# A change to a kernel

A Trainium2 kernel in raw Bass. Each change is traced through the code before it is run; then its result is given, and at the end why.

## The inputs

From the reference program:

~~~python
D_MODEL = 1024
BATCH = 1
SEQ = 512
DEPTH = 2
MEM_LEN = 256
ROPE_THETA = 10000.0
EPS = 1e-6
Q_BLOCK = 128
MAX_POS_OFFSET = 4096
DIFF_HEADS = 8
DIFF_HEAD_DIM = 64
DIFF_V_DIM = 2 * DIFF_HEAD_DIM
DIFF_QK_W = DIFF_HEADS * 2 * DIFF_HEAD_DIM
DIFF_V_W = DIFF_HEADS * DIFF_V_DIM
MLA_HEADS = 8
MLA_Q_LORA = 384
MLA_KV_LORA = 256
MLA_NOPE_DIM = 64
MLA_ROPE_DIM = 32
MLA_V_DIM = 64
MLA_QK_DIM = MLA_NOPE_DIM + MLA_ROPE_DIM
MLA_V_W = MLA_HEADS * MLA_V_DIM
CROSS_HEADS = 4
CROSS_HEAD_DIM = 128
CROSS_W = CROSS_HEADS * CROSS_HEAD_DIM
N_BRANCHES = 3
D_FF = 4 * D_MODEL
IN_SIZES = (DIFF_QK_W, DIFF_QK_W, DIFF_V_W, MLA_Q_LORA, MLA_KV_LORA + MLA_ROPE_DIM, CROSS_W, N_BRANCHES * D_MODEL)
IN_WIDTH = sum(IN_SIZES)
D_MIX = D_MODEL
W_GROUP = D_MIX // 4
HEAD_DIM = 64
ROT_DIM = HEAD_DIM // 4
ROPE_THETA_2 = 500000.0
DSA_HEADS = W_GROUP // HEAD_DIM
IDX_HEADS = 8
IDX_DIM = 32
IDX_ROT = IDX_DIM // 4
DSA_TOPK = 256
NSA_HEADS = W_GROUP // HEAD_DIM
CMP_LEN = 32
def setup_inputs(seed=0):
    out = dict(first_inputs(seed))
    for name, value in second_inputs(seed + 1).items():
        if name != "x":
            out[name + "_2"] = value
    return out
def setup_inputs(seed=0):
    import zlib
    import numpy as np
    out = dict(_drawn_inputs(seed))
    spreads = {}
    factors = {'g_mix': 4.753,
     'b_gate': 8.0,
     'diff_q_gain': 8.0,
     'diff_k_gain': 7.863,
     'diff_lambda': 3.702,
     'diff_out_gain': 7.744,
     'mla_qa_gain': 8.0,
     'mla_kva_gain': 8.0,
     'mla_q_gain': 8.0,
     'mla_k_gain': 8.0,
     'mem_gain': 8.0,
     'cross_q_gain': 8.0,
     'cross_k_gain': 8.0,
     'g_mlp': 2.876,
     'pe_cmp_2': 64.0,
     'norm_w_2': 4.89,
     'w_cmp_k_2': 8.0,
     'w_cmp_v_2': 3.893,
     'pool_scale_2': 8.0}
    for name, (base, spread) in spreads.items():
        noise = np.random.default_rng([zlib.crc32(name.encode()), seed]).standard_normal(out[name].shape)
        drawn = base * np.exp(spread * noise) if base else spread * noise
        out[name] = __import__('jax').numpy.asarray(drawn.astype(out[name].dtype))
    for name, factor in factors.items():
        out[name] = (out[name] * factor).astype(out[name].dtype)
    return out
~~~

## The kernel

This version passes the check below. Parts that the changes do not touch are left out, as marked.

~~~python
from contextlib import ExitStack
import math
import numpy as np
import concourse.bass as bass
from concourse import mybir
F32 = mybir.dt.float32
BF16 = mybir.dt.bfloat16
F32R = mybir.dt.float32r
I32 = mybir.dt.int32
ALU = mybir.AluOpType
ACT = mybir.ActivationFunctionType
AX = mybir.AxisListType
P = 128
SEQ, D, DEPTH, MEM = 512, 1024, 2, 256
TT = SEQ // P
KC = D // P
W512 = 512
EPS = 1e-6
NEG = -1e30
MARK = -3e38
DH, DHD = 8, 64
MH, MQK, MNOPE, MROPE, MV = 8, 96, 64, 32, 64
QLORA, KVLORA = 384, 256
CH, CHD = 4, 128
FF = 4 * D
C_DQ, C_DV, C_LAT, C_XQ, C_GATE = 0, 2048, 3072, 3744, 4256
LATW = QLORA + KVLORA + MROPE
HD2, IH, ID, TOPK = 64, 8, 32, 128
NCMP, CLEN, CSTR = 31, 32, 16
ROT, IROT = 16, 8
A_Q, A_K, A_V, A_QI, A_KI, A_WI = 0, 256, 320, 384, 640, 672
A_W = 680
Z_AGATE, Z_B, Z_BGATE, Z_C = 680, 936, 1588, 1844
B_Q, B_KC, B_VC, B_KS, B_VS, B_KW, B_VW, B_G = 0, 256, 320, 384, 448, 512, 576, 640
B_W = 652
SLOTS = 4
PARTS = 2
def slabs_of(groups):
    return [(name, k) for name, g in groups.items() if g.get("w") is not None for k in range(g["chunks"])]
class Order:
    def __init__(self, groups):
        self.groups = groups
        self.names = list(groups)
    def index(self, name):
        return self.names.index(name)
    def emptied(self, name):
        upto = self.names[:self.index(name) + 1]
        return (sum(self.groups[n]["by"] == "act" for n in upto),
                sum(self.groups[n]["by"] == "dve" for n in upto))
def program(nc, io, out):
    ctx = ExitStack()
    with ctx:
        def sb(name, shape, dt=F32):
            return ctx.enter_context(nc.sbuf_tensor(name, shape, dt))
        def sem(name):
            return ctx.enter_context(nc.semaphore(name))
        m = {}
        for name, floats in (("arena", 80 * 256), ("outs", 32 * 256)):
            m[name] = sb(name, [P, floats])
            m[name + "_at"] = nc.sbuf_base - 4 * floats
        m |= {
            "x": sb("x_res", [P, TT, D]),
            "ht": [sb(f"h_feature_major_{n}", [P, KC, SEQ], F32R) for n in ("high", "low")],
            "ring": sb("weight_ring", [P, SLOTS, W512]),
            "parts": sb("weight_parts", [P, PARTS, 2, W512], F32R),
            "zero": sb("zero", [P, 1]),
            "probs": sb("probs", [P, 2, 2, W512]),
            "probs_t": sb("probs_key_major", [P, 2, 2, W512]),
            "ident": sb("ident", [P, P]),
            "ident16": sb("ident16", [P, P], BF16),
            "causal16": sb("causal16", [P, P], BF16),
            "causal": sb("causal", [P, P]),
            "cmp16": sb("cmp_mask16", [P, TT, NCMP], BF16),
            "rope": sb("rope_tables", [P, TT, 96]),
            "small": sb("small", [P, 2304]),
            "negmax": sb("negmax", [P, 4, 2]),
            "rowsum": sb("rowsum", [P, 8, 2]),
            "recip": sb("recip", [P, 8, 2]),
        }
        assert m["arena_at"] % 32 == 0
        for name, where, at, chunks, width in (("memt", "arena_at", 0, KC, MEM), ("ot", "arena_at", 0, 16, SEQ),
                                               ("ut", "arena_at", 0, 16, SEQ), ("latt", "outs_at", 1024, 5, SEQ),
                                               ("mrg", "outs_at", 0, KC, SEQ)):
            m[name] = [nc.alloc_sbuf_tensor_at(f"{name}_{part}", [P, chunks, width], F32R,
                                               offset=m[where] + 4 * (at + k * chunks * width))
                       for k, part in enumerate(("high", "low"))]
        m["ps"] = ctx.enter_context(nc.psum_tensor("ps", [P, 8, W512], F32))
        loaded, tables, angles, sines, stored = (sem(n) for n in (
            "inputs_loaded", "tables_built", "angles_ready", "sines_ready", "output_stored"))
        prologue(nc, io, m, loaded, tables, angles, sines)
        one = {n: sem(n) for n in LAYER_SEMS}
        one["slab_landed"] = [sem(f"slab_landed{i}") for i in range(SLOTS)]
        layer_sems = range(one["slab_high"].num, one["slab_landed"][-1].num + 1)
        assert len(layer_sems) == len(LAYER_SEMS) + SLOTS
        with nc.Fori(0, DEPTH) as layer:
            block_one(nc, io, m, one, layer)
            nc.gpsimd.sem_clear(layer_sems)
            nc.all_engine_barrier()
        with nc.Fori(0, DEPTH) as layer:
            block_two(nc, io, m, one, layer)
            nc.gpsimd.sem_clear(layer_sems)
            nc.all_engine_barrier()
        epilogue(nc, io, m, out, loaded, tables, angles, sines, stored)
def prologue(nc, io, m, loaded, tables, angles, sines):
    small, rope = m["small"], m["rope"]
    pos_i = small[:, 0:TT].bitcast(I32)
    pos_f = small[:, TT:2 * TT]
    freq = small[:, 16:64]
    ang = small[:, 64:256].rearrange("p (t f) -> p t f", t=TT)
    turns = small[:, 256:448].rearrange("p (t f) -> p t f", t=TT)
    red = small[:, 448:832].rearrange("p (t f) -> p t f", t=TT)
    masks = small[:, 832:832 + P + TT * NCMP]
    C1 = 6.28125
    C2 = float(np.float32(2 * math.pi - C1))
    C3 = float(np.float32(2 * math.pi - C1 - C2))
    MAGIC = 1.5 * 2 ** 23
    PI = float(np.nextafter(np.float32(math.pi), np.float32(0)))
    with nc.Block() as block:
        @block.sync
        def _(sp):
            sp.dma_start(m["x"][:], io["x"].rearrange("a (t p) d -> p (a t) d", p=P)).then_inc(loaded, 16)
            sp.dma_start(m["ident"][:], io["c_ident"]).then_inc(loaded, 16)
            sp.dma_start(masks, io["c_masks"]).then_inc(loaded, 16)
            sp.dma_start(freq, io["c_freq"].partition_broadcast(P)).then_inc(loaded, 16)
            with nc.allow_non_contiguous_dma("positions, four bytes each"):
                sp.dma_start(pos_i, io["positions"].rearrange("a (t p) -> p (a t)", p=P)).then_inc(loaded, 16)
        @block.vector
        def _(dve):
            v = nc.vector
            dve.wait_ge(loaded, 5 * 16)
            v.memset(m["zero"][:], 0.0)
            v.tensor_copy(m["ident16"][:], m["ident"][:])
            v.tensor_copy(m["causal"][:], masks[:, 0:P])
            v.tensor_copy(m["causal16"][:], masks[:, 0:P])
            v.tensor_copy(m["cmp16"][:], masks[:, P:].rearrange("p (t n) -> p t n", t=TT))
            v.tensor_copy(pos_f, pos_i)
            v.drain()
            v.tensor_tensor(ang, pos_f.unsqueeze(2).broadcast_to([P, TT, 48]),
                            freq.unsqueeze(1).broadcast_to([P, TT, 48]), ALU.mult)
            v.drain()
            for k, shift in ((0, 0.25), (1, 0.0)):
                r = red[:, :, 48 * k:48 * (k + 1)]
                v.tensor_scalar(turns, ang, 1 / (2 * math.pi), shift, ALU.mult, ALU.add)
                v.drain()
                v.tensor_scalar(turns, turns, MAGIC, None, ALU.add)
                v.drain()
                v.tensor_scalar(turns, turns, MAGIC, None, ALU.subtract)
                v.drain()
                for i, c in enumerate((C1, C2, C3)):
                    v.scalar_tensor_tensor(r, turns, -c, ang if i == 0 else r, ALU.mult, ALU.add)
                    v.drain()
                if k == 0:
                    v.tensor_scalar(r, r, math.pi / 2, None, ALU.add)
                    v.drain()
                last = v.tensor_scalar(r, r, PI, -PI, ALU.min, ALU.max)
                v.drain()
            last = v.tensor_copy(small[:, 0:1], small[:, 1:2])
            last.then_inc(angles, 1)
        @block.scalar
        def _(act):
            act.wait_ge(angles, 1)
            nc.scalar.activation(rope[:], red, ACT.Sin).then_inc(sines, 1)
LAYER_SEMS = (
    "slab_high", "slab_split",
    "parts_free",
    "high_written",
    "banks_full",
    "act_emptied", "dve_emptied",
    "squares", "squares_used",
    "mean_squares", "roots",
    "small_loaded", "mem_loaded", "lam_dots", "lam_exps",
    "mem_normed", "h_normed", "cross_normed", "latent_normed", "diff_roped", "mla_roped",
    "outs_ready", "gated", "merging_done", "merged_high", "merged",
    "scores", "maxed", "exped", "turned", "turned_copied", "weighted", "finished",
    "index_scores", "index_relu", "index_added",
    "a_ready", "b_ready", "blocks_ready", "cmp_done", "cmp_ready", "chosen", "feature_done", "pooled",
    "w_small", "head_padded", "zeros", "h_normed_act", "row_scaled", "row_squares", "x_added",
)
class Layer:
    def __init__(self, nc, m, s, groups, layer):
        self.nc, self.m, self.s, self.groups, self.layer = nc, m, s, groups, layer
        self.order = Order(groups)
        self.slabs = slabs_of(groups)
        self.slab_at = {key: n for n, key in enumerate(self.slabs)}
        self.done = []
        self.highs = 0
    def banks(self, name):
        k = self.order.index(name) % 2
        return self.m["ps"][:, 4 * k:4 * k + 4, :]
    def load_slabs(self, sp):
        for n, (name, k) in enumerate(self.slabs):
            g = self.groups[name]
            if n >= SLOTS:
                sp.wait_ge(self.s["slab_split"], n - SLOTS + 1)
            c0, width = g["cols"]
            r0 = g.get("row0", 0) + k * P
            src = g["w"][bass.ds(self.layer, 1), r0:r0 + P, c0:c0 + width]
            sp.dma_start(self.m["ring"][:, n % SLOTS, 0:width],
                         src.rearrange("a p n -> (a p) n")).then_inc(self.s["slab_landed"][n % SLOTS], 16)
    def split_slabs(self, pool, between=None):
        for n, (name, k) in enumerate(self.slabs):
            if between and k == 0 and name in between:
                between[name]()
            width = self.groups[name]["cols"][1]
            raw = self.m["ring"][:, n % SLOTS, 0:width]
            high, low = (self.m["parts"][:, n % PARTS, j, 0:width] for j in range(2))
            pool.wait_ge(self.s["slab_landed"][n % SLOTS], 16 * (n // SLOTS + 1))
            if n >= PARTS:
                old, k_old = self.slabs[n - PARTS]
                if k_old == self.groups[old]["chunks"] - 1:
                    pool.wait_ge(self.s["banks_full"], self.order.index(old) + 1)
                else:
                    ended = sum(c < self.groups[x]["chunks"] - 1 for x, c in self.slabs[:n - PARTS + 1])
                    pool.wait_ge(self.s["parts_free"], ended)
            self.nc.gpsimd.tensor_tensor(high, raw, self.m["zero"][:].broadcast_to([P, width]),
                                         ALU.add).then_inc(self.s["slab_high"], 1)
            pool.wait_ge(self.s["slab_high"], n + 1)
            self.nc.gpsimd.tensor_tensor(low, raw, high.bitcast(F32), ALU.subtract).then_inc(self.s["slab_split"], 1)
    def emptied(self, eng, name):
        a, d = self.order.emptied(name)
        if a:
            eng.wait_ge(self.s["act_emptied"], a)
        if d:
            eng.wait_ge(self.s["dve_emptied"], d)
    def begin(self, pe, name):
        i = self.order.index(name)
        assert i == len(self.done), name
        self.done.append(name)
        if i >= 2:
            self.emptied(pe, self.order.names[i - 2])
    def project(self, pe, name, act, before=None):
        self.begin(pe, name)
        g, banks, parts = self.groups[name], self.banks(name), self.m["parts"]
        width, chunks, at = g["cols"][1], g["chunks"], g.get("at", 0)
        for k in range(chunks):
            n = self.slab_at[name, k]
            if before and k in before:
                before[k]()
            pe.wait_ge(self.s["slab_split"], n + 1)
            w = [parts[:, n % PARTS, j, 0:width] for j in range(2)]
            h = [part[:, at + k, :] for part in act]
            tiles = g.get("tiles", TT) if g["major"] == "token" else width // P
            for t in range(tiles):
                cut = slice(t * P, (t + 1) * P)
                for i, (a, b) in enumerate(((0, 0), (0, 1), (1, 0))):
                    if g["major"] == "token":
                        out, lhs, rhs = banks[:, t, 0:width], h[a][:, cut], w[b]
                    else:
                        out, lhs, rhs = banks[:, t, :], w[a][:, cut], h[b]
                    last = self.nc.tensor.matmul(out, lhs, rhs, start=k == 0 and i == 0, stop=k == chunks - 1 and i == 2)
            last.then_inc(self.s["banks_full" if k == chunks - 1 else "parts_free"], 1)
    def turn(self, pe, name, tiles, per_bank=W512):
        self.begin(pe, name)
        banks = self.banks(name)
        for bank, col, src in tiles:
            width = src.shape[1]
            dst = banks[0:width, bank, col:col + P]
            if width == P:
                last = self.nc.tensor.transpose(dst, src, self.m["ident"][:])
            else:
                last = self.nc.tensor.matmul(dst, src, self.m["ident"][:], start=True, stop=True)
        last.then_inc(self.s["banks_full"], 1)
    def turn_rows(self, pe, names, rows, normed):
        for name in names:
            self.begin(pe, name)
        for t, (signal, count) in enumerate(normed):
            pe.wait_ge(self.s[signal], count)
            for k, name in enumerate(names):
                for c in range(4):
                    src = rows[:, t, (4 * k + c) * P:(4 * k + c + 1) * P]
                    last = pe.transpose(self.banks(name)[:, c, t * P:(t + 1) * P], src, self.m["ident"][:])
                if t == TT - 1:
                    last.then_inc(self.s["banks_full"], 1)
    def row_scales(self, dve, stat):
        v = self.nc.vector
        v.drain()
        v.tensor_scalar(stat, stat, 1.0 / D, EPS, ALU.mult, ALU.add).then_inc(self.s["mean_squares"], 1)
    def norm_even(self, dve, stat, roots, rows, dst):
        v = self.nc.vector
        dve.wait_ge(self.s["roots"], roots)
        v.reciprocal(stat, stat).then_inc(self.s["row_scaled"], 1)
        v.drain()
        for t in range(0, TT, 2):
            v.tensor_scalar(dst[:, t, :], rows[:, t, :], stat[:, t:t + 1], None, ALU.mult).then_inc(self.s["h_normed"], 1)
    def norm_odd(self, act, stat, times, rows, dst):
        act.wait_ge(self.s["row_scaled"], times)
        for t in range(1, TT, 2):
            self.nc.scalar.activation(dst[:, t, :], rows[:, t, :], ACT.Copy, scale=stat[:, t:t + 1]).then_inc(self.s["h_normed_act"], 1)
    def squares_odd(self, act, stat, rows, junk):
        for t in range(1, TT, 2):
            last = self.nc.scalar.activation(junk[:, t, :], rows[:, t, :], ACT.Square, accum_out=stat[:, t:t + 1])
        last.then_inc(self.s["row_squares"], 1)
    def full(self, eng, name):
        eng.wait_ge(self.s["banks_full"], self.order.index(name) + 1)
    def write_high(self, name, pieces):
        self.full(self.nc.scalar, name)
        for high, low, src, gain in pieces:
            last = self.nc.scalar.activation(high, src, ACT.Copy, scale=gain)
        last.then_inc(self.s["high_written"], 1)
    def write_low(self, name, pieces):
        self.highs += 1
        self.nc.vector.wait_ge(self.s["high_written"], self.highs)
        for high, low, src, gain in pieces:
            last = self.nc.vector.scalar_tensor_tensor(low, src, gain, high.bitcast(F32), ALU.mult, ALU.subtract)
        last.then_inc(self.s["dve_emptied"], 1)
class Attention:
    def __init__(self, nc, m, s, units):
        self.nc, self.m, self.s, self.units = nc, m, s, units
    def steps(self, lo, hi, *parts, between=None):
        for i in range(lo, hi + max(lag for lag, _ in parts)):
            for lag, step in parts:
                if lo <= i - lag < hi:
                    step(i - lag)
            if between and i in between:
                between[i]()
    def scores(self, u):
        pe, a = self.nc.tensor, self.units[u]
        if u >= 2:
            pe.wait_ge(self.s["exped"], u - 1)
        if "after" in a:
            pe.wait_ge(self.s[a["after"][0]], a["after"][1])
        for j in range(2):
            bank = self.m["ps"][:, 2 * (u % 2) + j, :]
            last = pe.matmul(bank[:, 0:a["n"]], a["q"][j], a["k"][j], start=True, stop=a["mask"] is None)
            if a["mask"] is not None:
                rhs, col = a["mask"]
                last = pe.matmul(bank[:, col:col + rhs.shape[1]], self.m["ident16"][:], rhs, start=False, stop=True)
        last.then_inc(self.s["scores"], 1)
    def turn(self, u):
        pe, a = self.nc.tensor, self.units[u]
        pe.wait_ge(self.s["exped"], u + 1)
        if u >= 1:
            pe.wait_ge(self.s["turned_copied"], u)
        for j in range(2):
            for kb in range(0, a["n"], P):
                src = self.m["probs"][:, u % 2, j, kb:min(kb + P, a["n"])]
                width = src.shape[1]
                dst = self.m["ps"][0:width, 4 + j, kb:kb + P]
                if width == P:
                    last = pe.transpose(dst, src, self.m["ident"][:])
                else:
                    last = pe.matmul(dst, src, self.m["ident"][:], start=True, stop=True)
        last.then_inc(self.s["turned"], 1)
    def weight(self, u):
        pe, a = self.nc.tensor, self.units[u]
        pe.wait_ge(self.s["turned_copied"], u + 1)
        if u >= 2:
            pe.wait_ge(self.s["finished"], u - 1)
        blocks, rows = max(1, a["n"] // P), min(P, a["n"])
        for j in range(2):
            for kb in range(blocks):
                last = pe.matmul(self.m["ps"][:, 6 + u % 2, j * P:(j + 1) * P],
                                 self.m["probs_t"][0:rows, u % 2, j, kb * P:(kb + 1) * P], a["v"][j](kb),
                                 start=kb == 0, stop=kb == blocks - 1)
        last.then_inc(self.s["weighted"], 1)
    def maximum(self, u):
        dve, a = self.nc.vector, self.units[u]
        dve.wait_ge(self.s["scores"], u + 1)
        out = self.m["negmax"][:, u % 4, :]
        last = dve.tensor_reduce(out, self.m["ps"][:, 2 * (u % 2):2 * (u % 2) + 2, 0:a["n"]],
                                 AX.X, ALU.max, negate=True)
        if a.get("may_be_empty"):
            dve.drain()
            last = dve.tensor_scalar(out, out, 1e20, None, ALU.min)
        last.then_inc(self.s["maxed"], 1)
    def exp(self, u):
        act, a = self.nc.scalar, self.units[u]
        act.wait_ge(self.s["maxed"], u + 1)
        if u >= 2:
            act.wait_ge(self.s["turned"], u - 1)
        for j in range(2):
            last = act.activation(self.m["probs"][:, u % 2, j, 0:a["n"]],
                                  self.m["ps"][:, 2 * (u % 2) + j, 0:a["n"]], ACT.Exp,
                                  bias=self.m["negmax"][:, u % 4, j:j + 1],
                                  accum_out=self.m["rowsum"][:, u % 8, j:j + 1])
        last.then_inc(self.s["exped"], 1)
    def copy(self, u):
        act, a = self.nc.scalar, self.units[u]
        act.wait_ge(self.s["turned"], u + 1)
        if u >= 2:
            act.wait_ge(self.s["weighted"], u - 1)
        rows, width = min(P, a["n"]), max(P, a["n"])
        act.activation(self.m["probs_t"][0:rows, u % 2, :, 0:width], self.m["ps"][0:rows, 4:6, 0:width],
                       ACT.Copy).then_inc(self.s["turned_copied"], 1)
def view(buf, at, *shape):
    size = int(np.prod(shape))
    names = "abcd"[:len(shape)]
    flat = buf[:, at:at + size]
    if len(shape) == 1:
        return flat
    return flat.rearrange(f"p ({' '.join(names)}) -> p {' '.join(names)}",
                          **{n: x for n, x in zip(names[1:], shape[1:])})
class Columns:
    def __init__(self, buf):
        self.buf, self.at = buf, 0
    def take(self, *shape):
        got = view(self.buf, self.at, *shape)
        self.at += int(np.prod(shape))
        assert self.at <= self.buf.shape[1], self.at
        return got
def bc(ap, shape, *axes):
    for a in axes:
        ap = ap.unsqueeze(a)
    return ap.broadcast_to(list(shape))
def block_one(nc, io, m, s, layer):
    tok = lambda w, c0, width, chunks=KC, by="act", **kw: dict(w=w, cols=(c0, width), chunks=chunks, major="token", by=by, **kw)
    feat = lambda w, c0, chunks=KC, by="act", **kw: dict(w=w, cols=(c0, W512), chunks=chunks, major="feature", by=by, **kw)
    turned, parts = dict(by="act"), dict(by="dve")
    w_in = io["w_in"]
    groups = {
        "h_t0": parts, "h_t1": parts, "mem_t0": parts, "mem_t1": parts,
        "xq": tok(w_in, C_XQ, W512),
        "mk": tok(io["w_mem_kv"], 0, W512, tiles=2), "mv": tok(io["w_mem_kv"], W512, W512, tiles=2),
        "dq0": tok(w_in, 0, W512), "dq1": tok(w_in, W512, W512),
        "dk0": tok(w_in, 2 * W512, W512), "dk1": tok(w_in, 3 * W512, W512),
        "xq_t": turned, "mk_t": turned,
        "lat0": tok(w_in, C_LAT, W512), "lat1": tok(w_in, C_LAT + W512, 256),
        "dv0": tok(w_in, C_DV, W512), "lat_t0": parts, "lat_t1": parts,
        "d_t0": turned, "d_t1": turned, "dv1": tok(w_in, C_DV + W512, W512), "d_t2": turned, "d_t3": turned,
        "qb0": tok(io["w_mla_qb"], 0, W512, QLORA // P), "qb1": tok(io["w_mla_qb"], W512, MH * MQK - W512, QLORA // P),
        "kvb0": tok(io["w_mla_kvb"], 0, W512, KVLORA // P, at=3), "kvb1": tok(io["w_mla_kvb"], W512, W512, KVLORA // P, at=3),
        "m_t0": turned, "m_t1": turned, "m_t2": turned, "m_t3": turned,
    }
    merge_order = ["gate00", "o_t0", "o_t1", "gate01", "y00", "o_t2", "o_t3", "gate02", "y01", "y02"]
    merge_order += [f"{kind}1{b}" for b in range(3) for kind in ("gate", "y")]
    y_of = ((io["w_diff_o"], KC, 0), (io["w_mla_o"], 4, 8), (io["w_cross_o"], 4, 12))
    for name in merge_order:
        half, b = int(name[-2]) if name[0] != "o" else 0, int(name[-1])
        if name[0] == "g":
            groups[name] = feat(w_in, C_GATE + b * D + half * W512)
        elif name[0] == "y":
            groups[name] = feat(y_of[b][0], half * W512, y_of[b][1], by="dve", at=y_of[b][2])
        else:
            groups[name] = parts
    for half in range(2):
        groups[f"wo{half}"] = tok(io["w_out"], half * W512, W512, by="dve")
    groups["h2_t0"] = parts
    groups["h2_t1"] = parts
    ups = FF // W512 // 2
    for f in range(2):
        for j in range(ups):
            groups[f"up{f}{j}"] = feat(io["w_mlp1"], (f * ups + j) * W512, by="dve")
        for half in range(2):
            groups[f"down{f}{half}"] = tok(io["w_mlp2"], half * W512, W512, FF // P // 2, by="dve", row0=f * FF // 2)
    L = Layer(nc, m, s, groups, layer)
    full = L.full
    x, ht, arena, outs, ps, ident = m["x"], m["ht"], m["arena"], m["outs"], m["ps"], m["ident"]
    qk = view(arena, 0, TT, 2048)
    qkt = view(arena, 8192, 16, SEQ)
# ... lines 450 to 509 left out
    A = Attention(nc, m, s, units)
# ... lines 511 to 532 left out
    def four(name, dst, at, gains, width=SEQ):
        return [(dst[0][:, at + c, :], dst[1][:, at + c, :], L.banks(name)[:, c, 0:width], gains(at + c)) for c in range(4)]
# ... lines 535 to 539 left out
    split["lat_t1"] = [(latt[0][:, 4, :], latt[1][:, 4, :], L.banks("lat_t1")[:, 0, :], latg[:, 4:5])]
    split |= {f"o_t{k}": four(f"o_t{k}", ot, 4 * k, (lambda k: outg) if k < 2 else (lambda k: 1.0)) for k in range(4)}
    with nc.Block() as block:
        @block.sync
        def _(sp):
            sp.dma_start(memx, io["mem"].rearrange("a (t p) d -> p (a t) d", p=P)).then_inc(s["mem_loaded"], 16)
            L.load_slabs(sp)
        @block.gpsimd
        def _(pool):
            def pad_heads():
                L.emptied(pool, "kvb1")
                halves = (slice(0, 64), slice(64, 128))
                for j, r in enumerate(halves):
                    nc.gpsimd.memset(padded[r, :, 1 - j, :], 0.0).then_inc(s["zeros"], 1)
                    pool.wait_ge(s["zeros"], j + 1)
                for h in range(DH):
                    if h >= 2:
                        pool.wait_ge(s["scores"], U1 + TT * (h - 1))
                    for j, r in enumerate(halves):
                        nc.gpsimd.tensor_copy(padded[r, h % 2, j, :], qkt[r, h, :]).then_inc(s["head_padded"], 1)
                        pool.wait_ge(s["head_padded"], 2 * h + j + 1)
            L.split_slabs(pool, {"gate00": pad_heads})
        @block.tensor
        def _(pe):
            def halves(first, second):
                return {0: lambda: L.emptied(pe, first), 4: lambda: L.emptied(pe, second)}
# ... lines 566 to 605 left out
            for name in merge_order:
                if name[0] == "g":
                    L.project(pe, name, ht)
                elif name[0] == "y":
                    L.project(pe, name, ot, {0: lambda b=int(name[-1]): L.emptied(pe, ("o_t1", "o_t2", "o_t3")[b])})
                else:
                    k = int(name[-1])
                    if k == 0:
# ... lines 614 to 619 left out
            for f in range(2):
                for j in range(ups):
                    L.project(pe, f"up{f}{j}", ht, halves("h2_t0", "h2_t1") if f == j == 0 else None)
                for half in range(2):
                    L.project(pe, f"down{f}{half}", ut,
                              {4 * j: lambda j=j: L.emptied(pe, f"up{f}{j}") for j in range(ups)} if half == 0 else None)
        @block.scalar
        def _(act):
# ... lines 628 to 633 left out
            def roots(buf):
                root[0] += 1
                act.wait_ge(s["mean_squares"], root[0])
                a.activation(buf, buf, ACT.Sqrt).then_inc(s["roots"], 1)
            squares = [0]
            def square(name, tiles=TT):
                if squares[0]:
                    act.wait_ge(s["squares_used"], squares[0])
                squares[0] += 1
                a.activation(sq[:, 0:tiles * W512].rearrange("p (t n) -> p t n", t=tiles), L.banks(name)[:, 0:tiles, :],
                             ACT.Square).then_inc(s["squares"], 1)
            def empty(name, dst, tiles=4, width=W512):
                full(act, name)
                a.activation(dst, L.banks(name)[:, 0:tiles, 0:width], ACT.Copy).then_inc(emptied, 1)
            def scaled(name, pieces):
                full(act, name)
                for dst, bank, rows, width, gain in pieces:
                    last = a.activation(dst, L.banks(name)[0:rows, bank, 0:width], ACT.Copy, scale=gain)
                last.then_inc(emptied, 1)
# ... lines 653 to 665 left out
            roots(st_cross)
            for g, name in enumerate(("dq0", "dq1", "dk0", "dk1")):
                full(act, name)
                square(name)
# ... lines 670 to 743 left out
        def _(dve):
            v = nc.vector
            norm, used = [0], [0]
            def rstd(buf, sizes):
                v.drain()
                for part, size in sizes:
                    last = v.tensor_scalar(part, part, 1.0 / size, EPS, ALU.mult, ALU.add)
                last.then_inc(s["mean_squares"], 1)
                norm[0] += 1
                dve.wait_ge(s["roots"], norm[0])
                v.reciprocal(buf, buf)
                v.drain()
            def sum_squares(dst, src, junk):
                v.scalar_tensor_tensor(junk, src, 1.0, src, ALU.mult, ALU.mult, accum_out=dst)
            def head_sums(dst, tiles, heads, width):
                used[0] += 1
                dve.wait_ge(s["squares"], used[0])
                v.tensor_reduce(dst, sq[:, 0:tiles * heads * width].rearrange("p (t h d) -> p t h d", t=tiles, h=heads),
                                AX.X, ALU.add).then_inc(s["squares_used"], 1)
            for t in range(0, TT, 2):
# ... lines 764 to 783 left out
            v.drain()
            for kind, (g, tab) in enumerate(((0, cos), (1, sin), (1, cos), (0, sin))):
                for t in range(TT):
                    v.tensor_tensor(tabs[:, kind, t, :, :], qkg[:, :, 32 * g:32 * (g + 1)],
# ... lines 788 to 893 left out
            def square_mla(t, which):
                src, st = both[which]
                v.tensor_tensor(squared, src[:, t], src[:, t], ALU.mult)
                v.drain()
                v.tensor_reduce(st[:, t, :], squared, AX.X, ALU.add)
                v.drain()
            def mean_mla():
                v.tensor_scalar(st_both, st_both, 1.0 / MQK, EPS, ALU.mult, ALU.add).then_inc(s["mean_squares"], 1)
                norm[0] += 1
            def rstd_mla():
                dve.wait_ge(s["roots"], norm[0])
                v.reciprocal(st_both, st_both)
                v.drain()
                v.tensor_scalar(st_qm, st_qm, MQK ** -0.5, None, ALU.mult)
                v.drain()
            def scale_mla(t, which):
                src, st = both[which]
                last = v.tensor_tensor(src[:, t], src[:, t], bc(st[:, t, :], [P, MH, MQK], 2), ALU.mult)
                if t == TT - 1 and which:
                    last.then_inc(s["mla_roped"], 1)
# ... lines 914 to 918 left out
            L.emptied(dve, "kvb1")
            A.steps(U1, U2, (0, A.maximum), (3, finish), between={prep_first + k: f for k, f in enumerate(pieces)})
            A.steps(U2, U3, (0, A.maximum), (3, finish))
            v.drain()
# ... lines 923 to 932 left out
            for name in merge_order:
                if name[0] == "o":
                    L.write_low(name, split[name])
                elif name[0] == "y":
# ... lines 937 to 941 left out
                    g = gates[(3 * half + b) % 2]
                    v.tensor_tensor(merging if b == 0 else gated, L.banks(name), g, ALU.mult).then_inc(s["dve_emptied"], 1)
                    if b:
                        v.drain()
# ... lines 946 to 953 left out
            def add_to_x(name, half):
                full(dve, name)
                cols = x[:, :, half * W512:(half + 1) * W512]
                v.tensor_tensor(cols, L.banks(name), cols, ALU.add).then_inc(s["dve_emptied"], 1)
# ... lines 958 to 983 left out
def block_two(nc, io, m, s, layer):
# ... lines 985 to 999 left out
    L = Layer(nc, m, s, groups, layer)
# ... lines 1001 to 1028 left out
    units = []
    rows = (slice(0, 64), slice(64, 128))
    for p2 in range(2):
        for i in range(TT):
# ... lines 1033 to 1040 left out
    for p2 in range(2):
        for i in range(TT):
            n = (i + 1) * P
            units.append(dict(kind="dsa", pair=p2, i=i, n=n, mask=(chosen[:, i, 0:n] if i else m["causal16"][:], 0),
                              q=[b[:, p2, i * P:(i + 1) * P] for b in qa_pad], k=[kat[:, 0:n]] * 2,
                              v=[lambda kb: za[:, kb, A_V:A_V + P]] * 2, at=0))
    A = Attention(nc, m, s, units)
    U = len(units)
# ... lines 1049 to 1058 left out
    small += [(pool_w[r, k, g * HD2:(g + 1) * HD2], one("pool_w_2")[:, 2 * k + g].rearrange("a c d -> (a c) d"))
              for g, r in enumerate(rows) for k in range(2)]
    n_small = 16 * len(small)
    split = [[(ht[0][:, 4 * k + j, :], ht[1][:, 4 * k + j, :], L.banks(f"h_t{k}")[:, j, :], norm_w[:, 4 * k + j:4 * k + j + 1])
              for j in range(4)] for k in range(2)]
    with nc.Block() as block:
        @block.sync
        def _(sp):
            L.load_slabs(sp)
        @block.gpsimd
        def _(pool):
            nc.gpsimd.memset(pool_w, 0.0).then_inc(s["w_small"], 1)
            L.split_slabs(pool)
        @block.tensor
        def _(pe):
# ... lines 1074 to 1078 left out
            def index_scores(i, quad):
                name = f"ix{i}{quad}"
                L.begin(pe, name)
                for r in range(4):
                    last = t_.matmul(L.banks(name)[:, r, 0:(i + 1) * P], qit[32 * r:32 * r + 32, quad, i * P:(i + 1) * P],
                                     kit[32 * r:32 * r + 32, 0:(i + 1) * P], start=True, stop=True)
                last.then_inc(s["banks_full"], 1)
            pe.wait_ge(s["a_ready"], 1)
            L.turn(pe, "a_t0", [(b, t * P, src) for t in range(TT) for b, src in enumerate(
                (za[:, t, 0:P], za[:, t, P:2 * P], dup[:, 0, t, :], dup[:, 1, t, :]))])
            L.turn(pe, "a_t1", [(b, t * P, za[:, t, A_QI + b * P:A_QI + (b + 1) * P]) for t in range(TT) for b in range(2)])
# ... lines 1090 to 1093 left out
            pe.wait_ge(s["b_ready"], 1)
            L.turn(pe, "b_t0", [(b, t * P, src) for t in range(TT) for b, src in enumerate(
                (zb[:, t, 0:P], zb[:, t, P:2 * P], dup[:, 2, t, :], dup[:, 3, t, :]))])
            L.turn(pe, "b_t1", [(0, t * P, zb[:, t, B_KC:B_KC + P]) for t in range(TT)])
# ... lines 1098 to 1103 left out
            for j in range(CLEN):
                for b, r in enumerate(rows):
                    last = t_.matmul(L.banks("cmp")[0:NCMP, b, 0:HD2], blocks[r, j, :], wcmp[r, j, :],
                                     start=j == 0, stop=j == CLEN - 1)
# ... lines 1108 to 1125 left out
            pe.wait_ge(s["finished"], U)
            L.turn(pe, "mix_t", [(b, t * P, src[:, t, (b % 2) * P:(b % 2 + 1) * P]) for t in range(TT) for b, src in enumerate((oa, oa, ob, ob))])
            L.emptied(pe, "mix_t")
            L.project(pe, "wo0", mixed)
# ... lines 1130 to 1139 left out
            def empty(name, pieces):
                full(act, name)
                for dst, src, func, scale in pieces:
                    last = a.activation(dst, src, func, scale=scale)
                last.then_inc(done, 1)
            def relu_of(w):
                i, quad = index[w]
                name = f"ix{i}{quad}"
                full(act, name)
                if w >= 2:
                    act.wait_ge(s["index_added"], w - 1)
                a.activation(relu[:, w % 2, :, 0:(i + 1) * P], L.banks(name)[:, :, 0:(i + 1) * P], ACT.Relu,
                             scale=ID ** -0.5).then_inc(done, 1)
# ... lines 1153 to 1183 left out
        def _(dve):
            v = nc.vector
            def rotate(x1, x2, cos, sin, shape):
                a_, b_ = (view(tmp, 1024 * k, *shape)[0:x1.shape[0]] for k in range(2))
                v.tensor_tensor(a_, x2, sin, ALU.mult)
                v.tensor_tensor(b_, x1, sin, ALU.mult)
                v.drain()
                v.tensor_tensor(x1, x1, cos, ALU.mult)
                v.tensor_tensor(x2, x2, cos, ALU.mult)
                v.drain()
                v.tensor_tensor(x1, x1, a_, ALU.subtract)
                v.tensor_tensor(x2, x2, b_, ALU.add)
                v.drain()
            def rotate_heads(buf, at, heads, width, half, table):
                hv = buf[:, :, at:at + heads * width].rearrange("p t (h d) -> p t h d", h=heads)
                shape = (TT, heads, half)
                cs = [bc(rope2[:, :, table + k * half:table + (k + 1) * half], (P,) + shape, 2) for k in range(2)]
                rotate(hv[:, :, :, 0:half], hv[:, :, :, half:2 * half], cs[0], cs[1], shape)
# ... lines 1202 to 1227 left out
            def choose(i):
                n = (i + 1) * P
                for quad in range(2):
                    w = 2 * (i - 1) + quad
                    L.emptied(dve, f"ix{i}{quad}")
                    for r in range(4):
# ... lines 1234 to 1236 left out
                        if h == 0:
                            last = v.tensor_scalar(score[:, 0:n], src, wi, None, ALU.mult)
                        else:
                            last = v.scalar_tensor_tensor(score[:, 0:n], src, wi, score[:, 0:n], ALU.mult, ALU.add)
                        if r < 3:
# ... lines 1242 to 1290 left out
            def mix_in(src, at):
                v.tensor_copy(mixed[0][:, at:at + 4, :], src)
                v.drain()
                return v.tensor_tensor(mixed[1][:, at:at + 4, :], src, mixed[0][:, at:at + 4, :].bitcast(F32), ALU.subtract)
# ... lines 1295 to 1315 left out
            def finish(n):
# ... lines 1317 to 1324 left out
                sums = ps[:, 6 + n % 2, 0:2 * P].rearrange("p (j d) -> p j d", j=2)[:, :, unit["at"]:unit["at"] + HD2]
                cols = slice(p2 * P, (p2 + 1) * P)
                if unit["kind"] == "dsa":
                    v.tensor_tensor(oa[:, i, cols].rearrange("p (j d) -> p j d", j=2), sums, bc(r, [P, 2, HD2], 2),
# ... lines 1329 to 1333 left out
                dst = ob[:, i, cols].rearrange("p (j d) -> p j d", j=2)
                last = v.tensor_tensor(dst if unit["kind"] == 0 else part, sums, bc(r, [P, 2, HD2], 2), ALU.mult)
                if unit["kind"]:
                    v.drain()
# ... lines 1338 to 1355 left out
        def _(sp):
            sp.dma_start(gain, io["final_norm_w_2"].partition_broadcast(P)).then_inc(loaded, 16)
            for t in range(TT):
                sp.wait_ge(tables, t + 1)
                sp.dma_start(out[0, t * P:(t + 1) * P, :], y[:, t, :]).then_inc(stored, 16)
            sp.wait_ge(stored, 16 * TT)
        @block.scalar
        def _(act):
            act.wait_ge(angles, 2)
            nc.scalar.activation(st, st, ACT.Sqrt).then_inc(sines, 1)
        @block.vector
        def _(dve):
            v = nc.vector
            for t in range(TT):
                v.scalar_tensor_tensor(y[:, t, :], x[:, t, :], 1.0, x[:, t, :], ALU.mult, ALU.mult, accum_out=st[:, t:t + 1])
            v.drain()
            v.tensor_scalar(st, st, 1.0 / D, EPS, ALU.mult, ALU.add).then_inc(angles, 1)
            dve.wait_ge(sines, 2)
            v.reciprocal(st, st)
            v.drain()
            dve.wait_ge(loaded, 6 * 16)
            for t in range(TT):
                v.scalar_tensor_tensor(y[:, t, :], x[:, t, :], st[:, t:t + 1], gain, ALU.mult, ALU.mult).then_inc(tables, 1)
# ... lines 1379 to 1388 left out
    def rope2(pos, half):
        inv = (500000.0 ** (-np.arange(half, dtype=f) / f(half)).astype(np.float64)).astype(f)
        ang = pos.astype(f)[:, None] * inv[None, :]
        return np.concatenate([np.cos(ang), np.sin(ang)], axis=1).astype(f)
# ... lines 1393 to 1402 left out
_INS = ["x", "mem", "positions", "g_mix", "w_in", "b_gate", "diff_q_gain", "diff_k_gain", "diff_lambda",
# ... lines 1404 to 1407 left out
def kernel(**inputs):
# ... lines 1409 to 1413 left out
    for name, a in {**given, **constants()}.items():
        arrays[f"in_{name}"] = a
        io[name] = nc.dram_tensor(f"in_{name}", a.shape, mybir.dt.from_np(a.dtype), kind="ExternalInput").ap()
    out = nc.dram_tensor("out", (1, SEQ, D), F32, kind="ExternalOutput").ap()
# ... lines 1418 to 1421 left out
~~~

## The check

Each version is built for the chip and then run in the instruction-level simulator with its race detector on. The run must end, and the outputs must be finite and agree with the reference within bounds. A version can fail by a data race, a semaphore race, a deadlock, NaN or inf, wrong values, a read of memory that it has not written, or a refusal by the build. The simulator fills memory that was never written with NaN and refuses most reads of bytes that still belong to an earlier tile. The race detector takes semaphore waits and drains, with what follows from them, as order. Queue order serves between TensorE's matmuls and transposes, except in the row-tile case below; on another engine it does not order a compute instruction's write after an earlier compute instruction's read, whatever the distance. It also counts as data races, when nothing orders them, two engines on one PSUM bank and 32-partition quadrant, reads included; two matmuls from different row tiles of one tiling mode into one bank and quadrant; and two Pool instructions in which different Q7 cores both read or both write the same 16 partitions, the cores being counted from each operand's start partition. A wait on an engine's compute instruction covers its earlier compute instructions. Most reads of SBUF or PSUM bytes last written under another tensor's name are refused, padding included.

## Change 1, to the kernel above

~~~diff
--- before.py
+++ after.py
@@ -236,13 +236,14 @@
             n = self.slab_at[name, k]
             if before and k in before:
                 before[k]()
-            pe.wait_ge(self.s["slab_split"], n + 1)
             w = [parts[:, n % PARTS, j, 0:width] for j in range(2)]
             h = [part[:, at + k, :] for part in act]
             tiles = g.get("tiles", TT) if g["major"] == "token" else width // P
-            for t in range(tiles):
-                cut = slice(t * P, (t + 1) * P)
-                for i, (a, b) in enumerate(((0, 0), (0, 1), (1, 0))):
+            for i, (a, b) in enumerate(((0, 0), (1, 0), (0, 1))):
+                if i != 1:
+                    pe.wait_ge(self.s["slab_split" if b else "slab_high"], n + 1)
+                for t in range(tiles):
+                    cut = slice(t * P, (t + 1) * P)
                     if g["major"] == "token":
                         out, lhs, rhs = banks[:, t, 0:width], h[a][:, cut], w[b]
                     else:
~~~

### Trace

1. The diff has one hunk, in `Layer.project`.
   - The wait `pe.wait_ge(self.s["slab_split"], n + 1)` at the head of each chunk is removed.
   - The product loop becomes the outer loop and the tile loop the inner. The pair order changes from (0,0),(0,1),(1,0) to (0,0),(1,0),(0,1).
   - At `i` 0 and 2 a wait is added on `"slab_split" if b else "slab_high"`, value `n + 1`.
   - Touched: `parts` slots n % 2, halves 0 (high) and 1 (low); four PSUM banks per group; semaphores `slab_high` and `slab_split`. No buffer is new.

2. Do the accumulation flags survive the new order? `start=k == 0 and i == 0` now fires for t = 0..3 before any other product. Tile t owns bank `banks[:, t, ...]` in both branches, so each start clears only its own bank. The Trainium skill's PSUM page states that a `first_mm` matmul clears the one bank holding its output on the quadrants written. Tile 1's start cannot disturb tile 0. The stop falls at `i == 2` on the last chunk, and every bank receives three products per chunk. This closes for `tiles=2` (mk, mv) as well, where only banks 0 and 1 are used.

3. Are the three products still the same set? The pairs are high·high and the two cross terms, merely reordered. The fp32 sum order shifts, which is a rounding matter.

4. Token-major waits. The operands are `h[a][:, cut], w[b]`, so `b` selects the weight half. For xq, n=0:
   - `i`=0 waits `slab_high` ≥ 1 and reads w[0].
   - `i`=1 is (1,0) and reads w[0] again, still covered.
   - `i`=2 is (0,1), waits `slab_split` ≥ 1 and reads w[1].

   Pool increments `slab_high` on the high write and `slab_split` on the low write. A middle slab such as n=40 waits 41 and 41 in the same way. The last token slab before the gates is kvb1 k=1, waiting 98 and 98. Each read follows its own write.

5. Feature-major waits. The operands there are `w[a][:, cut], h[b]`: now `a` selects the weight half, while the wait still tests `b`. Does the low half get a wait before its first read? The first feature group in block one is gate00. Slabs before it: xq, mk, mv 24; dq0, dq1, dk0, dk1 32; lat0, lat1 16; dv0, dv1 16; qb0, qb1 6; kvb0, kvb1 4; total 98. So gate00 k=0 is n=98, parts slot 0, ring slot 2.
   - `i`=0, (0,0): waits `slab_high` ≥ 99, reads w[0] and h[0] for t = 0..3.
   - `i`=1, (1,0): `if i != 1` skips the wait. `w[1][:, cut]` is read, which is `parts[:, 0, 1, ...]`, the low half.
   - `i`=2, (0,1): waits `slab_split` ≥ 99, but reads w[0] and h[1].

   The wait for the low half therefore comes after the matmuls that need it.

6. Does anything else order that read after Pool's write? Pool runs the high add, which increments `slab_high` to 99, then `pool.wait_ge(self.s["slab_high"], n + 1)`, then the low subtract, which increments `slab_split` to 99. The same increment releases both PE and Pool. The newest `slab_split` wait PE has passed is 98, from slab 97, and it says nothing of slab 98's low write. The merge loop calls `L.project(pe, name, ht)` for a gate with no `before` hook. Later feature slabs repeat it: n=99 in slot 1 has only `slab_split` ≥ 99 behind it at `i`=1, where 100 is needed. The `y` hooks wait on emptied banks, and the first `up` hooks on `h2` ones; none is a wait on the split. The read of the low half and its write are unordered.

7. What would that read hold? Slot 0 low last held slab 96 (kvb1 k=0), written under the same tensor `parts`, so the bytes are neither unwritten nor foreign. Stale values could also damage the result, but the unordered pair exists on every schedule.

8. Reuse of `parts` in the other direction. Pool's gate for slab n is `parts_free` or `banks_full` of slab n−2, incremented by `last`, now `i`=2 of the final tile. The Trainium skill's TensorE page has matmuls completing in program order, so this covers every read of both halves. Ring reuse still goes by `slab_split`, which Pool alone increments.

9. Semaphore and hang questions. `slab_high` gains a second waiter, but its increments come only from Pool, each separated by Pool's own wait. PE's new waits are met no later than the old one, so no cycle appears.

10. Weighing: the token path holds, and flags, slot reuse and semaphores hold. The feature path reads the low weight half with no order after its write, first at gate00 in the first layer of block one. Wrong values would be a consequence, met later. The forecast is a data race between the TensorE read and the Pool write of `parts`.

Verdict before the run: it fails with a data race (chance of passing: 3 in 100).

### Result

The version failed with a data race.

~~~text
RaceCondition: Single-core race (core 0)
READ(weight_parts) without proper synchronization with prior op WRITE(weight_parts) which is Pool instruction #221, but this READ is only synchronized with Pool instructions through #220.
Prior Instruction I-2391 :  PL TensorTensor wait:S[slab_high]>=99 out=[dt.float32r@weight_parts_set+512:[[2048, 128], [1, 512]]] in=[dt.float32@weight_ring_set+1024:[[2048, 128], [1, 512]], dt.float32@weight_parts_set:[[2048, 128], [1, 512]]] op=AluOpType.subtract  update:S[slab_split]++1
Current Instruction I-6150 :  PE Matmult out=[dt.float32@ps_set+2048:[[4096, 128], [1, 512]]] in=[dt.float32r@h_feature_major_high_set:[[4096, 128], [1, 512]], dt.float32r@weight_parts_set+512:[[2048, 128], [1, 128]]] start_tensor_calc=False stop_tensor_calc=False tile_size=(128, 128) tile_position=(0, 0) 
~~~

## Trying a fix

Step 5 found this: I-6150 reads `weight_parts_set+512`, slot 0's low half, while Pool's subtract I-2391 (`slab_high` >= 99, #221) is uncovered. The feature line must take its weight half from `b`, which the wait tests; `project` alone holds the slip, for every feature group.

~~~diff
--- before.py
+++ after.py
@@ -248,5 +248,5 @@
                         out, lhs, rhs = banks[:, t, 0:width], h[a][:, cut], w[b]
                     else:
-                        out, lhs, rhs = banks[:, t, :], w[a][:, cut], h[b]
+                        out, lhs, rhs = banks[:, t, :], w[b][:, cut], h[a]
                     last = self.nc.tensor.matmul(out, lhs, rhs, start=k == 0 and i == 0, stop=k == chunks - 1 and i == 2)
             last.then_inc(self.s["banks_full" if k == chunks - 1 else "parts_free"], 1)
~~~

In both layouts `b` is now 0, 0, 1, so the low weight half is first read after `slab_split` reaches n + 1, and the high half after `slab_high` does. The three products, the flags and the final increment stay, and no wait is added. The remaining risk is the changed order of fp32 sums, which could tip a close choice in block two, and a fault elsewhere that the first one hid. Both look small. Chance of passing: 91 in 100.

The patched version passed the check.

The run confirms that with `w[b][:, cut], h[a]` no unordered read of `parts` remains and the outputs stay within bounds under the sum order it uses; the patched version was not run on a chip. That order is new in the token layout only: with `w[b]` and `h[a]` the feature layout again sums its products as before the change. The patch cures the fault and gives up nothing of the change: both high-weight products still precede the `slab_split` wait. A pair order chosen by layout, with the wait tied to the weight index, would also serve.

## Why change 1 failed

A wait chosen by one index need not cover the operand half that another index selects. In `project` both layouts share the pairs and the wait, so the weight half has to come from the same variable in both branches. The token branch had that already. Before the change, one wait for `slab_split` ≥ n + 1 stood ahead of all products of a chunk, so either variable was safe.

A chip would be open to harm too: the Trainium skill's overview says engines run in parallel and synchronize only through semaphores. PE could take slab 96's low part or a half-written one; the damage is not run.

The trace in hindsight. Step 5 decided it, and step 6 closed the other sources of order; both hold. The recount holds as well: 24 + 32 + 16 + 16 + 6 + 4 = 98 slabs before gate00, ring slot 98 % 4 = 2, parts slot 98 % 2 = 0. The result agrees with step 10 on which fault is met first: the checker stopped at the unordered pair. The stale slab 96 values of step 7 remain not run. Step 6 took PE's left-out lines 566 to 605 to hold no further wait on the split; the message, which finds PE synchronized only through Pool #220, bears that out. The patched version's pass supports steps 2, 3, 8 and 9 on flags, sum order (new in the token layout only), slot reuse and semaphores.

To carry over. When one wait is split by operand half and tied to a loop variable, check in every branch that this variable, and not its partner, indexes the guarded buffer, and that the trip which skips the wait reads only what an earlier wait covers.
